# A change to a kernel

A Trainium2 kernel in raw Bass. Each change is traced through the code before it is run; then its result is given, and at the end why.

## The inputs

From the reference program:

~~~python
D_MODEL = 1024
BATCH = 1
SEQ = 512
DEPTH = 1
CHUNK = 64
Q_BLOCK = 128
POOL_WIDTH = D_MODEL // 2
POOL_WINDOWS = (2, 4, 8, 16)
N_POOL_GROUPS = len(POOL_WINDOWS)
POOL_GROUP = POOL_WIDTH // N_POOL_GROUPS
SB_HEAD_DIM = 64
SB_HEADS = (D_MODEL // 2) // SB_HEAD_DIM
SB_WIDTH = SB_HEADS * SB_HEAD_DIM
IN_WIDTH = POOL_WIDTH + 3 * SB_WIDTH
N_BRANCHES = 2
D_FF = 4 * D_MODEL
RMS_EPS = 1e-6
DEPTH_2 = 2
N_META = 16
N_A_LAYERS = DEPTH_2 // 2
N_B_LAYERS = DEPTH_2 - N_A_LAYERS
NORM_EPS = 1e-6
GDN_QK_HEADS = 8
GDN_V_HEADS = 16
GDN_DK = 128
GDN_DV = 128
GDN_CONV = 4
GDN_CHUNK = 64
GDN_QK_W = GDN_QK_HEADS * GDN_DK
GDN_V_W = GDN_V_HEADS * GDN_DV
GDN_CONV_W = 2 * GDN_QK_W + GDN_V_W
GDN_IN_W = GDN_CONV_W + GDN_V_W + 2 * GDN_V_HEADS
MLA_HEADS = 16
MLA_NOPE = 128
MLA_ROPE = 64
MLA_V = 128
MLA_Q_RANK = 256
MLA_KV_RANK = 128
MLA_QK = MLA_NOPE + MLA_ROPE
MLA_V_W = MLA_HEADS * MLA_V
MLA_IN_W = MLA_Q_RANK + MLA_V_W
ROPE_THETA = 10000.0
def setup_inputs(seed=0):
    out = dict(first_inputs(seed))
    for name, value in second_inputs(seed + 1).items():
        if name != "x":
            out[name + "_2"] = value
    return out
def setup_inputs(seed=0):
    import zlib
    import numpy as np
    out = dict(_drawn_inputs(seed))
    spreads = {}
    factors = {'pool_scale': 3.732,
     'b_gate': 8.0,
     'g_post_mix': 3.021,
     'g_pre_mlp': 3.278,
     'g_post_mlp': 3.426,
     'pre_norm_2': 2.696,
     'post_norm_2': 3.822,
     'gdn_out_norm_2': 5.064,
     'kv_norm_2': 5.725,
     'kv_latent_norm_2': 5.904,
     'mla_q_latent_norm_2': 8.0}
    for name, (base, spread) in spreads.items():
        noise = np.random.default_rng([zlib.crc32(name.encode()), seed]).standard_normal(out[name].shape)
        drawn = base * np.exp(spread * noise) if base else spread * noise
        out[name] = __import__('jax').numpy.asarray(drawn.astype(out[name].dtype))
    for name, factor in factors.items():
        out[name] = (out[name] * factor).astype(out[name].dtype)
    return out
~~~

## The kernel

This version passes the check below. Parts that the changes do not touch are left out, as marked.

~~~python
import concourse.bass as bass
import numpy as np
from concourse import mybir
from contextlib import ExitStack
F32 = mybir.dt.float32
FR = mybir.dt.float32r
BF16 = mybir.dt.bfloat16
ALU = mybir.AluOpType
ACT = mybir.ActivationFunctionType
AX = mybir.AxisListType
P = 128
D = 1024
KT = D // P
SEQ, META = 512, 16
T = META + SEQ
HALF = T // 2
PW = KT * P
RING = 4
AHEAD = 2
# ... lines 20 to 25 stand in the diff
P_GATE = P_PAIR + 16
P_BR = P_GATE + 12
P_OUT = P_BR + 8
P_FF = P_OUT + 8
P_GDN = P_FF + 64
P_KV = P_GDN + 64
P_MLA = P_KV + 5
PANELS = P_MLA + 48
STREAM = PANELS + AHEAD
NAMES = ("g_pre_mix", "pool_scale", "b_gate", "g_post_mix", "g_pre_mlp", "g_post_mlp",
         "pre_norm_0", "post_norm_0", "pre_norm_1", "post_norm_1", "kv_norm",
         "kv_latent_norm", "q_latent_norm", "out_norm", "eps", "inverse")
# ... lines 38 to 50 left out
def tokens(c):
    return (0, META) if c == 0 else (META + P * (c - 1), P)
def two(ap):
    return ap.rearrange("p (a b) -> p a b", a=2)
def build(nc, A, out):
    ctx = ExitStack()
    with ctx:
# ... lines 58 to 67 left out
        small = sb("small", 768)
        with nc.sbuf_tensor("wp_s", [P, 1024], FR) as wpt:
            wp_s = wpt[:].rearrange("p (h n) -> p h n", h=2)
        qs_f = sb("qs_f", 1024)
# ... lines 72 to 74 left out
        HS = sb("h_split", 2 * KT * T, FR)[:].rearrange("p (h k t) -> p h k t", h=2, k=KT)
        sm = sb("sm", 6 * CHUNKS * 16)[:].rearrange("p (a c n) -> p a c n", a=6, c=CHUNKS)
        smg = sb("smg", 6 * CHUNKS * HG)[:].rearrange("p (a c n) -> p a c n", a=6, c=CHUNKS)
# ... lines 78 to 80 left out
        F = sb("work", 9408)
        with nc.sbuf_tensor("y_split", [P, 2 * KT * T], FR) as yt:
            Y = yt[:].rearrange("p (h k t) -> p h k t", h=2, k=KT)
        OV = sb("ov", 2 * KT * T)
        with nc.sbuf_tensor("aux", [P, 3200], FR) as AUX:
            pass
        AX2 = sb("aux_f", 3200)
# ... lines 88 to 90 left out
        PS = ctx.enter_context(nc.psum_tensor("ps", [P, 8, 512], F32))
        def acc2(b):
            return PS[:, b:b + 2, 0:HALF]
# ... lines 94 to 122 left out
        QKV = F[:, KT * T:2 * KT * T].rearrange("p (k t) -> p k t", k=KT)
        xp = (OV[:, 0:3 + T], OV[:, 532:532 + 3 + T])
        cv = (OV[:, 1064:1064 + T], OV[:, 1592:1592 + T])
        ee = (OV[:, 2120:2120 + T], OV[:, 2648:2648 + T])
        l2s = (OV[:, 3176:3176 + T], OV[:, 3704:3704 + T])
        l2r = (OV[:, 4232:4232 + T], OV[:, 4760:4760 + T])
        def quad(t, at):
            return t[:, at:at + 512].rearrange("p (h n) -> p h n", h=HG)
        M = [quad(OV, 512 * c) for c in range(CHUNKS)]
        TN = [quad(OV, 2560 + 512 * c) for c in range(CHUNKS)]
        AT = [quad(OV, 5120 + 512 * c) for c in range(CHUNKS)]
        U = [quad(AX2, 512 * c) for c in range(CHUNKS)]
        S = quad(OV, 7680)
        E = quad(F, 8448)
# ... lines 137 to 143 stand in the diff
        VT = OV[:, 4224:4224 + 5 * 512].rearrange("p (c n) -> p c n", c=CHUNKS)
        PR = (OV[:, 0:T], OV[:, T:2 * T])
        PT = tuple(OV[:, 1100 + 640 * i:1740 + 640 * i].rearrange("p (c n) -> p c n", c=CHUNKS)
                   for i in range(2))
        rt = (OV[:, 2400:2400 + T], OV[:, 2930:2930 + T])
        rk = (OV[:, 3600:3600 + T], OV[:, 5000:5000 + T])
        ckv = AUX[:, 0:2 * T].rearrange("p (h t) -> p h t", h=2)
        cq = AUX[:, 2 * T:2 * T + 4 * SEQ].rearrange("p (h k t) -> p h k t", h=2, k=2)
        ba_e = OV[:, 3200:3440].rearrange("p (a c n) -> p a c n", a=3, c=CHUNKS)
        al_e = OV[:, 3440:3456]
        zm = (OV[:, 7000:7512], OV[:, 7512:8024])
        sems = {}
        def sem(name):
            if name not in sems:
                sems[name] = ctx.enter_context(nc.semaphore(name))
            return sems[name]
        landed = [sem(f"landed{i}") for i in range(RING)]
        hi_ready = sem("hi_ready")
        lo_ready = sem("lo_ready")
        used = sem("panel_used")
        def mat(i, n=P):
            return mats[0:n, i, 0:n]
        def col(name, i=0, n=P):
            return cols[0:n, COL[name] + i:COL[name] + i + 1]
        def turn(p, i, length):
            return p if i is None else p + i * length
        def split_high(act, p, i=None, length=0):
            s = p % RING
            rounds = 16 * (p // RING + 1)
            act.wait_ge(landed[s], rounds if i is None else rounds + i * (16 * length // RING))
            if p >= RING:
                act.wait_ge(used, turn(p - RING + 1, i, length))
            act.activation(wsp[:, s, 0, :], raw[:, s, :], ACT.Copy).then_inc(hi_ready, 1)
        def split_low(pool, p, i=None, length=0):
            s = p % RING
            pool.wait_ge(hi_ready, turn(p + 1, i, length))
            pool.tensor_tensor(wsp[:, s, 1, :], raw[:, s, :], wsp[:, s, 0, :].bitcast(F32),
                               ALU.subtract).then_inc(lo_ready, 1)
        def mm3(pe, o, wh, wl, xh, xl, start, stop):
            pe.matmul(o, wh, xh, start=start, stop=False)
            pe.matmul(o, wh, xl, start=False, stop=False)
            return pe.matmul(o, wl, xh, start=False, stop=stop)
# ... lines 186 to 190 left out
        def panel(p, kt):
            s = p % RING
            c = slice(kt * P, (kt + 1) * P)
            return wsp[:, s, 0, c], wsp[:, s, 1, c]
        def tile_512(pe, p, b, x, i=None, length=0, x_ready=None, signal=True):
            pe.wait_ge(lo_ready, turn(p + 1, i, length))
# ... lines 197 to 201 left out
            last.then_inc(used, 1)
        def tile_T(pe, p, b, x, i=None, length=0, x_ready=None):
            pe.wait_ge(lo_ready, turn(p + 1, i, length))
            for kt in range(KT):
                if x_ready is not None:
                    pe.wait_ge(*split_ready(x_ready, kt + 1))
                last = mm3t(pe, b, *panel(p, kt), x, kt, kt == 0, kt == KT - 1)
            last.then_inc(used, 1)
# ... lines 210 to 218 left out
        def norm_squares(act, tag, src, N, ready=None):
            for kt in range(KT):
                if ready is not None:
                    act.wait_ge(*ready(kt))
                if kt >= 2:
                    act.wait_ge(sem("norm_sum"), nth(tag, max(1, kt - 2), KT - 1))
                act.activation(N["sq"][kt % 2], src(kt), ACT.Square).then_inc(sem("norm_sq"), 1)
        def norm_sum(dve, tag, N):
            for kt in range(1, KT):
                dve.wait_ge(sem("norm_sq"), nth(tag, kt + 1))
                if kt > 1:
                    dve.wait_ge(sem("norm_sum"), nth(tag, kt - 1, KT - 1))
                dve.tensor_tensor(N["sum"], N["sq"][0] if kt == 1 else N["sum"], N["sq"][kt % 2],
                                  ALU.add).then_inc(sem("norm_sum"), 1)
        def norm_mean(pe, tag, N, wide, b=4, m=MEAN_D):
            pe.wait_ge(sem("norm_sum"), nth(tag, KT - 1, KT - 1))
# ... lines 235 to 240 left out
        def norm_rsqrt(act, tag, N, wide, b=4):
# ... lines 242 to 244 left out
            act.activation(dst, src, ACT.Ln, bias=col("eps")).then_inc(sem("norm_ln"), 1)
            act.wait_ge(sem("norm_ln"), nth(tag, 1, 1))
            act.activation(N["rs"], N["rs"], ACT.Exp, scale=-0.5).then_inc(sem("norm_rs"), 1)
# ... lines 248 to 281 left out
        def nth_z(g, t):
            return gst(g, 12, 16 + 8 + t + 1)
        def nth_mz(g, t):
            return gst(g, 4, 16 + 48 + t + 1)
        def clamp(dve, count, buf):
            dve.wait_ge(sem("sig_exp"), count)
            dve.tensor_scalar(buf, buf, BIG, None, ALU.min).then_inc(sem("sig_min"), 1)
        def sigmoid(act, count, buf, out_ap):
            act.wait_ge(sem("sig_min"), count)
            act.activation(buf, buf, ACT.Ln, bias=1.0).then_inc(sem("sig_ln"), 1)
            act.wait_ge(sem("sig_ln"), count)
            act.activation(out_ap, buf, ACT.Exp, scale=-1.0).then_inc(sem("sigmoid"), 1)
# ... lines 294 to 300 left out
        def gst(i, n, k):
            return i * n + k
# ... lines 303 to 367 left out
        def _(act):
# ... lines 369 to 397 left out
            with act.Fori(0, 4) as i:
# ... lines 399 to 408 left out
                   .then_inc(sem("sig_exp"), 1)
                sigmoid(act, i + 1, ge[0], gates[:, bass.ds(i, 1), :].rearrange("p a t -> p (a t)"))
                for j in range(2):
# ... lines 412 to 428 left out
                    for k in range(4):
                        st = 3 - k
                        act.wait_ge(sem("att_tri"), gst(i, 8, 4 * j + k + 1))
                        act.activation(aprob[:, TRI_OFF[st]:TRI_OFF[st] + SEQ - P * st],
                                       PS[:, 4 + st, P * st:SEQ], ACT.Exp).then_inc(sem("att_p"), 1)
                act.wait_ge(sem("att_pv"), gst(i, 2, 2))
                act.activation(Y[:, 0, bass.ds(4 + i, 1), REAL].rearrange("p a t -> p (a t)"),
                               PS[:, 3, :], ACT.Copy).then_inc(sem("o_hi"), 1)
            with act.Fori(0, 3) as i:
                for j in range(4):
                    b = j % 2
                    split_high(act, P_GATE + AHEAD + j, i, 4)
                    act.wait_ge(used, turn(P_GATE + j + 1, i, 4))
                    act.activation(ge[b], PS[:, b, :], ACT.Exp, scale=-1.0, bias=negb[:, bass.ds(4 + 4 * i + j, 1)])\
                       .then_inc(sem("sig_exp"), 1)
                    sigmoid(act, gst(i, 4, 4 + j + 1), ge[b],
                            gates[:, bass.ds(4 + 4 * i + j, 1), :].rearrange("p a t -> p (a t)"))
            with act.Fori(0, 2) as i:
                for j in range(4):
                    split_high(act, P_BR + AHEAD + j, i, 4)
                    act.wait_ge(sem("br_sum"), gst(i, 4, j + 1))
                    act.activation(HS[:, 0, bass.ds(4 * i + j, 1), REAL].rearrange("p a t -> p (a t)"),
                                   br_a[j % 2], ACT.Copy).then_inc(sem("br_hi"), 1)
# ... lines 452 to 459 left out
            with act.Fori(0, 4) as r:
                for m in range(8):
# ... lines 462 to 464 left out
                    act.wait_ge(used, turn(P_FF + m + 1, r, 16))
# ... lines 466 to 469 left out
                    act.activation(Y[:, 0, m, REAL], relu[b], ACT.Square).then_inc(sem("ff_hi"), 1)
# ... lines 471 to 479 left out
            act.activation(ba_e[:, 0, :, :], PS[:, 6, 0:160].rearrange("p (c n) -> p c n", c=CHUNKS)[:, :, 0:16],
                           ACT.Exp, scale=-1.0).then_inc(sem("ba_act"), 1)
            act.activation(al_e, rows_ab[:, 0:16], ACT.Exp).then_inc(sem("ba_act"), 1)
# ... lines 483 to 485 left out
            act.activation(ba_e[:, 2, :, :], ba_e[:, 2, :, :], ACT.Exp, scale=-1.0).then_inc(sem("ba_act"), 1)
            act.wait_ge(sem("ba_act"), 4)
            act.activation(ba_e[:, 2, :, :], ba_e[:, 2, :, :], ACT.Ln, bias=1.0).then_inc(sem("ba_act"), 1)
            act.wait_ge(sem("ba_pe"), 2)
            gcp = PS[:, 6, 0:160].rearrange("p (c a n) -> p c a n", c=CHUNKS, a=2)
            act.activation(sm[:, 2, :, :], gcp[:, :, 0, :], ACT.Copy).then_inc(sem("ba_act"), 1)
            act.activation(sm[:, 5, :, :], gcp[:, :, 1, :], ACT.Exp).then_inc(sem("ba_act"), 1)
            act.wait_ge(sem("ba_act"), 7)
            act.activation(sm[:, 3, :, :], sm[:, 2, :, :], ACT.Exp).then_inc(sem("ba_act"), 1)
            act.wait_ge(sem("ba_dve"), 7)
            act.activation(sm[:, 4, :, :], sm[:, 4, :, :], ACT.Exp).then_inc(sem("ba_act"), 1)
            with act.Fori(0, NG) as g:
                def lnexp(t):
                    sigmoid(act, nth_conv(g, t), ee[t % 2], ee[t % 2])
                for t in range(8):
                    split_high(act, P_GDN + AHEAD + t, g, 16)
                    act.wait_ge(used, turn(P_GDN + t + 1, g, 16))
# ... lines 503 to 511 left out
                    act.activation(ee[t % 2], cv[t % 2], ACT.Exp, scale=-1.0).then_inc(sem("sig_exp"), 1)
                lnexp(7)
                for t in range(4):
# ... lines 515 to 518 left out
                    act.activation(l2s[t % 2], QKV[:, t, :], ACT.Square).then_inc(sem("l2_sq"), 1)
# ... lines 520 to 525 left out
                    act.activation(l2r[t % 2], l2r[t % 2], ACT.Exp, scale=-0.5).then_inc(sem("l2_rs"), 1)
                for c in range(CHUNKS):
# ... lines 528 to 533 left out
                    act.activation(e, e, ACT.Exp, scale=-1.0).then_inc(sem("g_e"), 1)
                for s, (l, c) in enumerate(STEPS):
                    n = tokens(c)[1]
                    act.wait_ge(sem("g_q"), gst(g, NS, s + 1))
                    if s >= 2:
                        act.wait_ge(sem("g_d2"), gst(g, NS, s - 1))
                    rows = n // 2 if l == LEVELS - 1 else n
                    start = n // 2 if l == LEVELS - 1 else 0
# ... lines 542 to 584 stand in the diff
            norm_squares(act, "n4", lambda k: X[:, k, :], N2, ready=lambda k: added("nC", k + 1))
            norm_rsqrt(act, "n4", N2, True)
            norm_high(act, "n4", N2, hs(ALL))
            split_high(act, P_KV + AHEAD)
            act.wait_ge(used, P_KV + 1)
            act.activation(two(N2["sq"][0]), acc2(0), ACT.Square).then_inc(sem("lat_act"), 1)
            act.wait_ge(sem("lat_pe"), 1)
            act.activation(two(rt[0]), acc2(6), ACT.Ln, bias=col("eps")).then_inc(sem("lat_act"), 1)
            act.wait_ge(sem("lat_act"), 2)
            act.activation(rt[0], rt[0], ACT.Exp, scale=-0.5).then_inc(sem("lat_act"), 1)
            act.wait_ge(sem("lat_dve"), 1)
            act.activation(ckv[:, 0, :], rt[1], ACT.Copy).then_inc(sem("lat_act"), 1)
            split_high(act, P_KV + AHEAD + 1)
            split_high(act, P_KV + AHEAD + 2)
            act.wait_ge(used, P_KV + 3)
            norm_high(act, "n5", N2, hs(ALL))
            for t in range(2):
                split_high(act, P_KV + AHEAD + 3 + t)
                act.wait_ge(used, P_KV + 3 + t + 1)
                act.activation(N2r["sq"][t], PS[:, t, :], ACT.Square).then_inc(sem("lat_act"), 1)
            act.wait_ge(sem("lat_pe"), 2)
            act.activation(N2r["rs"], PS[:, 4, :], ACT.Ln, bias=col("eps")).then_inc(sem("lat_act"), 1)
            act.wait_ge(sem("lat_act"), 7)
            act.activation(N2r["rs"], N2r["rs"], ACT.Exp, scale=-0.5).then_inc(sem("lat_act"), 1)
            for t in range(2):
                act.wait_ge(sem("lat_dve"), 6 + 2 * t)
                act.activation(cq[:, 0, t, :], N2r["tmp"][t], ACT.Copy).then_inc(sem("lat_act"), 1)
            SCALE = float(192 ** -0.5)
            with act.Fori(0, NG) as g:
                split_high(act, P_MLA + AHEAD, g, 12)
                act.wait_ge(sem("m_kn"), g + 1)
                for h in range(HG):
                    act.activation(two(KN[:, h, :]), acc2(2 * h), ACT.Copy).then_inc(sem("kn_ev"), 1)
                split_high(act, P_MLA + AHEAD + 1, g, 12)
                act.wait_ge(used, turn(P_MLA + 2, g, 12))
# ... lines 620 to 650 left out
                for t in range(4):
                    split_high(act, P_MLA + AHEAD + 3 + t, g, 12)
                    c = gst(g, 4, t + 1)
                    act.wait_ge(used, turn(P_MLA + 3 + t + 1, g, 12))
                    if t >= 2:
                        act.wait_ge(sem("z_lo"), gst(g, 4, 16 + t - 1))
                    act.activation(zm[t % 2], PS[:, t % 2, :], ACT.Exp, scale=-1.0).then_inc(sem("sig_exp"), 1)
                    sigmoid(act, nth_mz(g, t), zm[t % 2], zm[t % 2])
                    act.wait_ge(sem("z_y"), 16 + c)
                    act.activation(Y[:, 0, t, REAL], zm[t % 2], ACT.Copy).then_inc(sem("z_hi"), 1)
# ... lines 661 to 665 left out
        def _(dve):
            def heads(ap, n, w):
                return ap.unsqueeze(2).to_broadcast([n, HG, w])
            def mat_h(i, n):
                return mats[0:n, i, 0:n].unsqueeze(1).to_broadcast([n, HG, n])
            def pairs(ap, n, w):
                return ap.unsqueeze(2).to_broadcast([n, 2, 2, w])
            def by_pair(ap):
                return ap.rearrange("p (a b) n -> p a b n", a=2)
            def bank(b, n, w, parts=HG):
                return PS[0:n, b, 0:parts * P].rearrange("p (h n) -> p h n", h=parts)[:, :, 0:w]
# ... lines 677 to 685 left out
            dve.tensor_tensor(wba_s[:, 1, :, :], wba_raw.rearrange("p (k n) -> p k n", k=KT),
                              wba_s[:, 0, :, :].bitcast(F32), ALU.subtract).then_inc(sem("wp_lo"), 1)
# ... lines 688 to 724 left out
            with dve.Fori(0, 4) as i:
# ... lines 726 to 742 left out
                dve.tensor_tensor(Y[:, 1, bass.ds(4 + i, 1), REAL].rearrange("p a t -> p (a t)"), PS[:, 3, :],
                                  Y[:, 0, bass.ds(4 + i, 1), REAL].rearrange("p a t -> p (a t)").bitcast(F32),
                                  ALU.subtract).then_inc(sem("o_lo"), 1)
# ... lines 746 to 748 left out
            dve.wait_ge(sem("sigmoid"), 16)
            with dve.Fori(0, 2) as i:
                for j in range(4):
# ... lines 752 to 754 left out
                    dve.wait_ge(used, turn(P_BR + j + 1, i, 4))
                    dve.tensor_tensor(br_a[b], PS[:, 2 * b, :], gate(0), ALU.mult).then_inc(sem("br_t"), 1)
# ... lines 757 to 760 left out
                    dve.tensor_tensor(br_a[b], br_a[b], br_b[b], ALU.add).then_inc(sem("br_sum"), 1)
# ... lines 762 to 766 left out
            with dve.Fori(0, 2) as i:
                for j in range(4):
                    dve.wait_ge(used, turn(P_OUT + j + 1, i, 4))
# ... lines 770 to 777 left out
            with dve.Fori(0, 4) as r:
                for m in range(8):
                    b, c = m % 2, gst(r, 8, m + 1)
                    dve.wait_ge(sem("ff_relu"), c)
                    dve.tensor_tensor(relu2[b], relu[b], relu[b], ALU.mult).then_inc(sem("ff_sq"), 1)
# ... lines 783 to 786 left out
                for m in range(8):
                    dve.wait_ge(used, turn(P_FF + 8 + m + 1, r, 16))
# ... lines 789 to 799 left out
            dve.tensor_tensor(ba_e[:, 1, :, :], ba[:, :, 16:32], dt_row, ALU.add).then_inc(sem("ba_dve"), 1)
            dve.tensor_scalar(ba_e[:, 0, :, :], ba_e[:, 0, :, :], 1.0, None, ALU.add).then_inc(sem("ba_dve"), 1)
# ... lines 802 to 805 left out
            dve.scalar_tensor_tensor(out=ba_e[:, 1, :, :], in0=ba_e[:, 1, :, :], scalar=0.0,
                                     in1=ba_e[:, 2, :, :], op0=ALU.max, op1=ALU.add).then_inc(sem("ba_dve"), 1)
            dve.wait_ge(sem("ba_dve"), 4)
            dve.wait_ge(sem("ba_act"), 2)
            dve.tensor_tensor(ba_e[:, 1, :, :], ba_e[:, 1, :, :],
                              al_e.unsqueeze(1).to_broadcast([P, CHUNKS, 16]), ALU.mult).then_inc(sem("ba_dve"), 1)
            dve.wait_ge(sem("ba_dve"), 5)
            dve.tensor_scalar(sm[:, 1, :, :], ba_e[:, 1, :, :], -1.0, None, ALU.mult).then_inc(sem("ba_dve"), 1)
# ... lines 814 to 818 left out
            dve.tensor_tensor(sm[:, 3, :, :], sm[:, 3, :, :], sm[:, 0, :, :], ALU.mult).then_inc(sem("ba_dve"), 1)
# ... lines 820 to 823 left out
            with dve.Fori(0, NG) as g:
# ... lines 825 to 832 left out
                def gated(t):
                    dve.wait_ge(sem("sigmoid"), nth_conv(g, t))
                    dve.tensor_tensor(QKV[:, t, :], cv[t % 2], ee[t % 2], ALU.mult).then_inc(sem("g_act"), 1)
                for t in range(8):
# ... lines 837 to 842 left out
                    for k in range(1, 4):
                        dve.wait_ge(sem("g_taps"), gst(g, 24, 3 * t + k))
                        dve.scalar_tensor_tensor(out=y, in0=x[:, k:k + T], scalar=cwg[:, 4 * t + k:4 * t + k + 1],
                                                 in1=y, op0=ALU.mult, op1=ALU.add)\
                           .then_inc(sem("g_taps") if k < 3 else sem("g_conv"), 1)
                    if t:
                        gated(t - 1)
                    clamp(dve, nth_conv(g, t), ee[t % 2])
                gated(7)
                for t in range(4):
                    dve.wait_ge(sem("l2_rs"), gst(g, 4, t + 1))
                    dve.wait_ge(sem("g_act"), gst(g, 8, 8))
# ... lines 855 to 861 stand in the diff
                    e = E[0:n, :, 0:n]
                    dve.wait_ge(sem("g_gr"), at)
                    if c:
                        dve.wait_ge(sem("g_at2"), at - 1)
                    dve.tensor_tensor(e, bank(4, n, n), heads(smg[0:n, 2, c, :], n, n), ALU.subtract)\
                       .then_inc(sem("g_d"), 1)
                    dve.wait_ge(sem("g_kk"), at)
                    dve.wait_ge(sem("g_e"), at)
                    kk = bank(5, n, n)
                    m, a = M[c][0:n, :, 0:n], AT[c][0:n, :, 0:n]
                    dve.tensor_tensor(by_pair(m), pairs(kk[:, 0:2, :], n, n), by_pair(e), ALU.mult)\
                       .then_inc(sem("g_m1"), 1)
                    dve.tensor_tensor(by_pair(a), pairs(kk[:, 2:4, :], n, n), by_pair(e), ALU.mult)\
# ... lines 875 to 878 left out
                    dve.tensor_tensor(a, a, mat_h(TRI_U, n), ALU.mult).then_inc(sem("g_at2"), 1)
# ... lines 880 to 889 left out
                for s in range(NS + 1):
                    if s < NS:
# ... lines 892 to 900 left out
                        u = joined(U[c][0:rows, :, 0:n], l, 1)
                        dve.tensor_tensor(u, u, joined(bank(2 + s % 2, rows, n), l, 1), ALU.subtract)\
                           .then_inc(sem("g_u"), 1)
                    if s - 1 in TURNED:
                        k = TURNED.index(s - 1)
                        l, c = STEPS[s - 1]
                        n = tokens(c)[1]
                        dve.wait_ge(sem("g_tr"), gst(g, NT, k + 1))
                        if k == 0:
# ... lines 910 to 961 stand in the diff
                    dve.wait_ge(sem("g_add"), gst(g, 8, m + 1))
                    dve.tensor_tensor(two(accT[:, m, :]), two(accT[:, m, :]), acc2(2 * (m % 2)), ALU.add)\
                       .then_inc(sem("g_add"), 1)
            norm_sum(dve, "nC", N2)
            norm_add(dve, "nC", lambda k: accT[:, k, :], "post_norm_0", N2, ALL)
            norm_sum(dve, "n4", N2)
            norm_apply(dve, "n4", lambda k: X[:, k, :], "kv_norm", N2, hs(ALL))
            dve.wait_ge(sem("lat_act"), 3)
            dve.scalar_tensor_tensor(out=two(rt[1]), in0=acc2(0), scalar=col("kv_latent_norm"), in1=two(rt[0]),
                                     op0=ALU.mult, op1=ALU.mult).then_inc(sem("lat_dve"), 1)
            dve.wait_ge(sem("lat_act"), 4)
            dve.tensor_tensor(ckv[:, 1, :], rt[1], ckv[:, 0, :].bitcast(F32), ALU.subtract)\
               .then_inc(sem("lat_dve"), 1)
            dve.wait_ge(used, P_KV + 3)
            dve.tensor_tensor(two(rk[0]), acc2(2), two(rope[:, 0, :]), ALU.mult).then_inc(sem("lat_dve"), 1)
            dve.tensor_tensor(two(rk[1]), acc2(4), two(rope[:, 1, :]), ALU.mult).then_inc(sem("lat_dve"), 1)
            dve.wait_ge(sem("lat_dve"), 4)
            dve.tensor_tensor(krope, rk[0], rk[1], ALU.add).then_inc(sem("lat_dve"), 1)
            norm_apply(dve, "n5", lambda k: X[:, k, :], "pre_norm_1", N2, hs(ALL), need="n4")
            for t in range(2):
                dve.wait_ge(sem("lat_act"), 8)
                dve.scalar_tensor_tensor(out=N2r["tmp"][t], in0=PS[:, t, :], scalar=col("q_latent_norm", t),
                                         in1=N2r["rs"], op0=ALU.mult, op1=ALU.mult).then_inc(sem("lat_dve"), 1)
# ... lines 985 to 989 left out
            with dve.Fori(0, NG) as g:
                dve.wait_ge(used, turn(P_MLA + 1, g, 12))
# ... lines 992 to 994 left out
                dve.wait_ge(used, turn(P_MLA + 3, g, 12))
# ... lines 996 to 1032 left out
                for t in range(4):
                    b, c = t % 2, gst(g, 4, t + 1)
                    clamp(dve, nth_mz(g, t), zm[b])
                    dve.wait_ge(sem("sigmoid"), nth_mz(g, t))
                    dve.tensor_tensor(zm[b], PS[:, b, :], zm[b], ALU.mult).then_inc(sem("z_silu"), 1)
                    dve.wait_ge(sem("z_silu"), 16 + c)
                    if t == 0:
                        dve.wait_ge(sem("m_oev"), gst(g, 16, 16))
                    dve.tensor_tensor(zm[b], QN[:, t, :], zm[b], ALU.mult).then_inc(sem("z_y"), 1)
                    dve.wait_ge(sem("z_hi"), 16 + c)
                    dve.tensor_tensor(Y[:, 1, t, REAL], zm[b], Y[:, 0, t, REAL].bitcast(F32), ALU.subtract)\
                       .then_inc(sem("z_lo"), 1)
                for m in range(8):
                    if m % 2 == 0:
                        dve.wait_ge(used, turn(P_MLA + 7 + m // 2 + 1, g, 12))
# ... lines 1048 to 1053 left out
        def _(pe):
            def quads(b, h, n, w):
                return PS[0:n, b, h * P:h * P + w]
# ... lines 1057 to 1118 left out
                    pe.wait_ge(sem("sig_exp"), gst(i, 4, 4 + j - 1))
                    tile_512(pe, P_GATE + j, j % 2, HS, i, 4)
            pe.wait_ge(sem("sig_exp"), 16)
# ... lines 1122 to 1167 left out
            with pe.Fori(0, NG) as g:
# ... lines 1169 to 1184 left out
                def decay_rows(b, c):
                    n = tokens(c)[1]
                    for h in range(HG):
                        last = pe.matmul(quads(b, h, P, n), smg[0:n, 1, c, h:h + 1].to_broadcast([n, P]),
                                         mat(TRI_U, n), start=True, stop=True)
                    return last
                for c in range(CHUNKS):
# ... lines 1192 to 1195 left out
                    decay_rows(4, c).then_inc(sem("g_gr"), 1)
# ... lines 1197 to 1245 left out
                for s, (l, c) in enumerate(STEPS):
# ... lines 1247 to 1256 left out
                    for h in range(HG):
                        last = pe.matmul(PS[first, s % 2, h * P + second.start:h * P + n],
                                         CL[s % 2][second, h, first], U[c][second, h, second],
                                         start=True, stop=True)
                    last.then_inc(sem("g_q"), 1)
                    if s:
                        join(s - 1)
                    if s - 2 in TURNED:
                        turn_u(s - 2)
                join(NS - 1)
                pe.wait_ge(sem("g_u"), gst(g, NS, NS))
                def norm_o(c):
# ... lines 1269 to 1330 stand in the diff
                        m = 2 * t + half
# ... lines 1332 to 1337 stand in the diff
            norm_mean(pe, "nC", N2, True)
            norm_mean(pe, "n4", N2, True)
            tile_T(pe, P_KV, 0, HS, x_ready="n4")
            pe.wait_ge(sem("lat_act"), 1)
            for a in range(2):
                last = pe.matmul(PS[:, 6 + a, 0:HALF], mat(MEAN_128), N2["sq"][0][:, a * HALF:(a + 1) * HALF],
                                 start=True, stop=True)
            last.then_inc(sem("lat_pe"), 1)
            pe.wait_ge(sem("norm_rs"), nth("n4", 1, 1))
            for t in range(2):
                tile_T(pe, P_KV + 1 + t, 2 + 2 * t, HS)
# ... lines 1349 to 1357 left out
            with pe.Fori(0, NG) as g:
                pe.wait_ge(sem("m_add"), gst(g, 8, 8))
                pe.wait_ge(lo_ready, turn(P_MLA + 1, g, 12))
# ... lines 1361 to 1372 left out
                last.then_inc(used, 1)
                for q in range(2):
                    pe.wait_ge(lo_ready, turn(P_MLA + 1 + q + 1, g, 12))
# ... lines 1376 to 1385 left out
                    last.then_inc(used, 1)
# ... lines 1387 to 1429 left out
                for t in range(4):
                    if t >= 2:
                        pe.wait_ge(sem("z_silu"), gst(g, 4, 16 + t - 1))
                    tile_512(pe, P_MLA + 3 + t, t % 2, HS, g, 12)
                pe.wait_ge(sem("z_lo"), gst(g, 4, 16 + 4))
                for t in range(4):
                    pe.wait_ge(lo_ready, turn(P_MLA + 7 + t + 1, g, 12))
# ... lines 1437 to 1443 left out
                    last.then_inc(used, 1)
                pe.wait_ge(lo_ready, turn(P_MLA + 12, g, 12))
                pe.wait_ge(sem("m_add"), gst(g, 8, 8 + 8))
                pe.matmul(PS[:, 7, 0:2], panel(P_MLA + 11, 0)[0], cq[:, 0, 0, 0:2],
                          start=True, stop=True).then_inc(used, 1)
# ... lines 1449 to 1543 left out
~~~

## The check

Each version is built for the chip and then run in the instruction-level simulator with its race detector on. The run must end, and the outputs must be finite and agree with the reference within bounds. A version can fail by a data race, a semaphore race, a deadlock, NaN or inf, wrong values, a read of memory that it has not written, or a refusal by the build. The simulator fills memory that was never written with NaN and refuses most reads of bytes that still belong to an earlier tile. The race detector takes semaphore waits and drains, with what follows from them, as order. Queue order serves between TensorE's matmuls and transposes, except in the row-tile case below; on another engine it does not order a compute instruction's write after an earlier compute instruction's read, whatever the distance. It also counts as data races, when nothing orders them, two engines on one PSUM bank and 32-partition quadrant, reads included; two matmuls from different row tiles of one tiling mode into one bank and quadrant; and two Pool instructions in which different Q7 cores both read or both write the same 16 partitions, the cores being counted from each operand's start partition. A wait on an engine's compute instruction covers its earlier compute instructions. Most reads of SBUF or PSUM bytes last written under another tensor's name are refused, padding included.

## Change 1, to the kernel above

~~~diff
--- before.py
+++ after.py
@@ -20,6 +20,7 @@
 NG = 4
 HG = 4
 CHUNKS = 5
+LATER = CHUNKS - 1
 BIG = 1.0e18
 P_U = 0
 P_PAIR = P_U + 4
@@ -137,7 +138,9 @@
         CL = (E, quad(AX2, 2560))
         QS = (quad(qs_f, 0), quad(qs_f, 512))
         VB, KD, R, VN, QD, SQO, RO = (quad(OV, 512 * i) for i in range(7))
-        zz = (OV[:, 8448 - 2 * T:8448 - T], OV[:, 8448 - T:8448])
+        SD = quad(OV, 4112)
+        zrow = (OV[:, 3584:3584 + T], qs_f[:, 0:T], F[:, 8448:8448 + T], AX2[:, 2560:2560 + T])
+        zsig = small[:, 0:T]
         KN = F[:, 4224:4224 + 4 * T].rearrange("p (h t) -> p h t", h=HG)
         QN = F[:, 6336:6336 + 4 * SEQ].rearrange("p (h t) -> p h t", h=HG)
         QR = F[:, 8384:8384 + 2 * SEQ].rearrange("p (h t) -> p h t", h=2)
@@ -542,43 +545,58 @@
                     act.activation(QS[s % 2][0:rows, :, start:n],
                                    PS[0:rows, s % 2, :].rearrange("p (h n) -> p h n", h=HG)[:, :, start:n],
                                    ACT.Copy).then_inc(sem("g_qs"), 1)
-                for c in range(CHUNKS):
-                    o, n = tokens(c)
+                def bank(b, w):
+                    return PS[:, b, :].rearrange("p (h n) -> p h n", h=HG)[:, :, 0:w]
+                def norm_o(c):
+                    n = tokens(c)[1]
                     at = gst(g, CHUNKS, c + 1)
-                    def bank(b, w=n):
-                        return PS[:, b, :].rearrange("p (h n) -> p h n", h=HG)[:, :, 0:w]
-                    act.wait_ge(sem("g_gr2"), at)
-                    if c:
-                        act.wait_ge(sem("g_o"), at - 1)
-                    act.activation(QD[:, :, 0:n], bank(2), ACT.Exp).then_inc(sem("g_eg"), 1)
-                    act.wait_ge(sem("g_vn"), at)
-                    if c:
-                        act.wait_ge(sem("g_su"), at - 1)
-                    act.activation(VN[0:n, :, :], PS[0:n, 4, :].rearrange("p (h n) -> p h n", h=HG),
-                                   ACT.Copy).then_inc(sem("g_vns"), 1)
-                    act.wait_ge(sem("g_o"), at)
-                    act.activation(SQO[:, :, 0:n], bank(5), ACT.Square).then_inc(sem("g_sqo"), 1)
                     act.wait_ge(sem("g_on"), at)
                     if c:
                         act.wait_ge(sem("g_store"), at - 1)
-                    act.activation(RO[:, :, 0:n], bank(7), ACT.Ln, bias=col("eps")).then_inc(sem("g_oln"), 1)
+                    act.activation(RO[:, :, 0:n], bank(2, n), ACT.Ln, bias=col("eps")).then_inc(sem("g_oln"), 1)
                     act.wait_ge(sem("g_oln"), at)
                     act.activation(RO[:, :, 0:n], RO[:, :, 0:n], ACT.Exp, scale=-0.5)\
                        .then_inc(sem("g_ro"), 1)
-                for t in range(4):
-                    split_high(act, P_GDN + AHEAD + 8 + t, g, 16)
-                    c = gst(g, 4, t + 1)
-                    act.wait_ge(used, turn(P_GDN + 8 + t + 1, g, 16))
-                    if t == 0:
-                        act.wait_ge(sem("g_store"), gst(g, CHUNKS, CHUNKS))
-                    if t >= 2:
-                        act.wait_ge(sem("z_lo"), gst(g, 4, t - 1))
-                    act.activation(two(zz[t % 2]), acc2(2 * (t % 2)), ACT.Exp, scale=-1.0)\
-                       .then_inc(sem("sig_exp"), 1)
-                    sigmoid(act, nth_z(g, t), zz[t % 2], zz[t % 2])
-                    act.wait_ge(sem("z_y"), c)
-                    act.activation(Y[:, 0, t, :], zz[t % 2], ACT.Copy).then_inc(sem("z_hi"), 1)
-                for t in range(4):
+                def exp_z(t):
+                    act.wait_ge(sem("z_copy"), gst(g, 4, t + 1))
+                    if t:
+                        act.wait_ge(sem("z_silu"), gst(g, 4, t))
+                    act.activation(zsig, zrow[t], ACT.Exp, scale=-1.0).then_inc(sem("sig_exp"), 1)
+                def sigmoid_z(t):
+                    sigmoid(act, nth_z(g, t), zsig, zsig)
+                def high_y(t):
+                    act.wait_ge(sem("z_y"), gst(g, 4, t + 1))
+                    act.activation(Y[:, 0, t, :], zrow[t], ACT.Copy).then_inc(sem("z_hi"), 1)
+                for c in range(CHUNKS):
+                    n = tokens(c)[1]
+                    at = gst(g, CHUNKS, c + 1)
+                    if c < 4:
+                        split_high(act, P_GDN + AHEAD + 8 + c, g, 16)
+                    if c:
+                        act.wait_ge(sem("g_gr2"), gst(g, LATER, c))
+                        if c > 1:
+                            act.wait_ge(sem("g_o"), at - 1)
+                        act.activation(QD[:, :, 0:n], bank(2, n), ACT.Exp).then_inc(sem("g_eg"), 1)
+                        norm_o(c - 1)
+                    act.wait_ge(sem("g_vn"), at)
+                    if c:
+                        act.wait_ge(sem("g_o"), at - 1)
+                    act.activation(VN[0:n, :, :], PS[0:n, 3, :].rearrange("p (h n) -> p h n", h=HG),
+                                   ACT.Copy).then_inc(sem("g_vns"), 1)
+                    if 1 <= c < 4:
+                        exp_z(c - 1)
+                    act.wait_ge(sem("g_o"), at)
+                    act.activation(SQO[:, :, 0:n], bank(4, n), ACT.Square).then_inc(sem("g_sqo"), 1)
+                    if 1 <= c < 4:
+                        sigmoid_z(c - 1)
+                split_high(act, P_GDN + AHEAD + 12, g, 16)
+                norm_o(CHUNKS - 1)
+                exp_z(3)
+                high_y(0)
+                sigmoid_z(3)
+                for t in range(1, 4):
+                    high_y(t)
+                for t in range(1, 4):
                     split_high(act, P_GDN + AHEAD + 12 + t, g, 16)
             norm_squares(act, "nC", lambda k: accT[:, k, :], N2, ready=lambda k: (sem("g_add"), 8 * (NG + 1)))
             norm_rsqrt(act, "nC", N2, True)
@@ -855,7 +873,6 @@
                     dve.scalar_tensor_tensor(out=QKV[:, t, :], in0=QKV[:, t, :],
                                              scalar=float(128 ** -0.5) if t < 2 else 1.0, in1=l2r[t % 2],
                                              op0=ALU.mult, op1=ALU.mult).then_inc(sem("l2_done"), 1)
-                dve.memset(S, 0.0).then_inc(sem("g_s"), 1)
                 for c in range(CHUNKS):
                     n = tokens(c)[1]
                     at = gst(g, CHUNKS, c + 1)
@@ -910,52 +927,87 @@
                             dve.wait_ge(sem("g_t0"), gst(g, CHUNKS, CHUNKS))
                         dve.tensor_copy(joined(TN[c][0:n, :, 0:n], l, 0), joined(bank(4 + k % 2, n, n), l, 0))\
                            .then_inc(sem("g_tn"), 1)
+                def store(c):
+                    o, n = tokens(c)
+                    dve.wait_ge(sem("g_ro"), gst(g, CHUNKS, c + 1))
+                    dve.tensor_tensor(QKV[:, 4:8, o:o + n], bank(4, P, n), RO[:, :, 0:n], ALU.mult)\
+                       .then_inc(sem("g_store"), 1)
+                def copy_z(t):
+                    dve.wait_ge(used, turn(P_GDN + 8 + t + 1, g, 16))
+                    dve.tensor_copy(two(zrow[t]), acc2(6)).then_inc(sem("z_copy"), 1)
+                def silu_z(t):
+                    dve.wait_ge(sem("z_copy"), gst(g, 4, t + 1))
+                    dve.wait_ge(sem("sigmoid"), nth_z(g, t))
+                    dve.tensor_tensor(zrow[t], zrow[t], zsig, ALU.mult).then_inc(sem("z_silu"), 1)
+                def gate_y(t):
+                    dve.wait_ge(sem("z_silu"), gst(g, 4, t + 1))
+                    dve.wait_ge(sem("g_store"), gst(g, CHUNKS, CHUNKS))
+                    dve.scalar_tensor_tensor(out=zrow[t], in0=QKV[:, 4 + t, :], scalar=col("out_norm"),
+                                             in1=zrow[t], op0=ALU.mult, op1=ALU.mult).then_inc(sem("z_y"), 1)
+                def low_y(t):
+                    dve.wait_ge(sem("z_hi"), gst(g, 4, t + 1))
+                    dve.tensor_tensor(Y[:, 1, t, :], zrow[t], Y[:, 0, t, :].bitcast(F32), ALU.subtract)\
+                       .then_inc(sem("z_lo"), 1)
                 for c in range(CHUNKS):
                     o, n = tokens(c)
-                    at = gst(g, CHUNKS, c + 1)
-                    if c:
-                        dve.wait_ge(sem("g_r"), at - 1)
+                    at, later = gst(g, CHUNKS, c + 1), gst(g, LATER, c)
+                    if c == 1:
+                        dve.wait_ge(sem("g_vn"), at - 1)
+                    if c > 1:
+                        dve.wait_ge(sem("g_r"), later - 1)
                     dve.wait_ge(sem("g_kt"), at)
                     dve.tensor_tensor(VB[0:n, :, :], bank(1, n, P), heads(smg[0:n, 0, c, :], n, P), ALU.mult)\
                        .then_inc(sem("g_vb"), 1)
                     if c:
-                        dve.wait_ge(sem("g_su"), at - 1)
-                    for q in range(2):
-                        dve.tensor_tensor(KD[0:n, 2 * q:2 * q + 2, :],
-                                          PS[0:n, 0, q * P:(q + 1) * P].unsqueeze(1).to_broadcast([n, 2, P]),
-                                          smg[0:n, 4, c, 2 * q:2 * q + 2].unsqueeze(2).to_broadcast([n, 2, P]),
-                                          ALU.mult).then_inc(sem("g_kd"), 1)
-                    dve.wait_ge(sem("g_eg"), at)
-                    dve.tensor_tensor(by_pair(QD[:, :, 0:n]), by_pair(QD[:, :, 0:n]),
-                                      pairs(QKV[:, 0:2, o:o + n], P, n), ALU.mult).then_inc(sem("g_qd"), 1)
-                    dve.wait_ge(sem("g_ks"), at)
-                    dve.tensor_tensor(R[0:n, :, :], bank(3, n, P), heads(smg[0:n, 3, c, :], n, P), ALU.mult)\
-                       .then_inc(sem("g_r1"), 1)
-                    dve.wait_ge(sem("g_r1"), at)
-                    dve.wait_ge(sem("g_vb"), at)
-                    dve.tensor_tensor(R[0:n, :, :], VB[0:n, :, :], R[0:n, :, :], ALU.subtract)\
-                       .then_inc(sem("g_r"), 1)
-                    dve.wait_ge(sem("g_su"), at)
-                    dve.wait_ge(sem("g_s"), gst(g, CHUNKS + 1, c + 1))
-                    dve.tensor_tensor(S, S, heads(smg[:, 5, c, :], P, P), ALU.mult).then_inc(sem("g_s1"), 1)
-                    dve.wait_ge(sem("g_s1"), at)
-                    dve.tensor_tensor(S, S, bank(6, P, P), ALU.add).then_inc(sem("g_s"), 1)
-                    dve.wait_ge(sem("g_ro"), at)
-                    dve.tensor_tensor(QKV[:, 4:8, o:o + n], bank(5, P, n), RO[:, :, 0:n], ALU.mult)\
-                       .then_inc(sem("g_store"), 1)
-                for t in range(4):
-                    b, c = t % 2, gst(g, 4, t + 1)
-                    clamp(dve, nth_z(g, t), zz[b])
-                    dve.wait_ge(sem("sigmoid"), nth_z(g, t))
-                    dve.tensor_tensor(two(zz[b]), acc2(2 * b), two(zz[b]), ALU.mult).then_inc(sem("z_silu"), 1)
-                    dve.wait_ge(sem("z_silu"), c)
-                    if t == 0:
-                        dve.wait_ge(sem("g_store"), gst(g, CHUNKS, CHUNKS))
-                    dve.scalar_tensor_tensor(out=zz[b], in0=QKV[:, 4 + t, :], scalar=col("out_norm"), in1=zz[b],
-                                             op0=ALU.mult, op1=ALU.mult).then_inc(sem("z_y"), 1)
-                    dve.wait_ge(sem("z_hi"), c)
-                    dve.tensor_tensor(Y[:, 1, t, :], zz[b], Y[:, 0, t, :].bitcast(F32), ALU.subtract)\
-                       .then_inc(sem("z_lo"), 1)
+                        dve.wait_ge(sem("g_ks"), later)
+                        dve.tensor_tensor(R[0:n, :, :], bank(3, n, P), heads(smg[0:n, 3, c, :], n, P), ALU.mult)\
+                           .then_inc(sem("g_r1"), 1)
+                        dve.wait_ge(sem("g_r1"), later)
+                        dve.wait_ge(sem("g_vb"), at)
+                        dve.tensor_tensor(R[0:n, :, :], VB[0:n, :, :], R[0:n, :, :], ALU.subtract)\
+                           .then_inc(sem("g_r"), 1)
+                    if c < LATER:
+                        if c:
+                            dve.wait_ge(sem("g_su"), later)
+                        for q in range(2):
+                            dve.tensor_tensor(KD[0:n, 2 * q:2 * q + 2, :],
+                                              PS[0:n, 0, q * P:(q + 1) * P].unsqueeze(1).to_broadcast([n, 2, P]),
+                                              smg[0:n, 4, c, 2 * q:2 * q + 2].unsqueeze(2).to_broadcast([n, 2, P]),
+                                              ALU.mult).then_inc(sem("g_kd"), 1)
+                    if c:
+                        if c < LATER:
+                            dve.wait_ge(sem("g_s"), later)
+                            dve.tensor_tensor(SD, S, heads(smg[:, 5, c, :], P, P), ALU.mult)\
+                               .then_inc(sem("g_s1"), 1)
+                        dve.wait_ge(sem("g_eg"), later)
+                        dve.tensor_tensor(by_pair(QD[:, :, 0:n]), by_pair(QD[:, :, 0:n]),
+                                          pairs(QKV[:, 0:2, o:o + n], P, n), ALU.mult).then_inc(sem("g_qd"), 1)
+                        store(c - 1)
+                    if c >= 2:
+                        silu_z(c - 2)
+                    if 1 <= c < 4:
+                        copy_z(c - 1)
+                    if c < LATER:
+                        dve.wait_ge(sem("g_su"), gst(g, LATER, c + 1))
+                        if c:
+                            dve.wait_ge(sem("g_s1"), gst(g, LATER - 1, c))
+                            dve.tensor_tensor(S, SD, bank(5, P, P), ALU.add).then_inc(sem("g_s"), 1)
+                        else:
+                            dve.tensor_copy(S, bank(5, P, P)).then_inc(sem("g_s"), 1)
+                    if 1 <= c < 4:
+                        clamp(dve, nth_z(g, c - 1), zsig)
+                store(CHUNKS - 1)
+                gate_y(0)
+                copy_z(3)
+                clamp(dve, nth_z(g, 3), zsig)
+                gate_y(1)
+                low_y(0)
+                gate_y(2)
+                low_y(1)
+                silu_z(3)
+                gate_y(3)
+                low_y(2)
+                low_y(3)
                 for m in range(8):
                     if m % 2 == 0:
                         dve.wait_ge(used, turn(P_GDN + 12 + m // 2 + 1, g, 16))
@@ -1269,62 +1321,80 @@
                     n = tokens(c)[1]
                     at = gst(g, CHUNKS, c + 1)
                     pe.wait_ge(sem("g_sqo"), at)
-                    if c:
-                        pe.wait_ge(sem("g_oln"), at - 1)
+                    if c < CHUNKS - 1:
+                        pe.wait_ge(sem("g_eg"), gst(g, LATER, c + 1))
                     for h in range(HG):
-                        last = pe.matmul(quads(7, h, P, n), mat(MEAN_128), SQO[:, h, 0:n], start=True, stop=True)
+                        last = pe.matmul(quads(2, h, P, n), mat(MEAN_128), SQO[:, h, 0:n], start=True, stop=True)
                     last.then_inc(sem("g_on"), 1)
+                def z_part(t, a, k0, k1):
+                    if a == 0:
+                        pe.wait_ge(lo_ready, turn(P_GDN + 8 + t + 1, g, 16))
+                        if t:
+                            pe.wait_ge(sem("z_copy"), gst(g, 4, t))
+                    for kt in range(k0, k1):
+                        c = slice(a * HALF, (a + 1) * HALF)
+                        last = mm3(pe, PS[:, 6 + a, 0:HALF], *panel(P_GDN + 8 + t, kt),
+                                   HS[:, 0, kt, c], HS[:, 1, kt, c], kt == 0, kt == KT - 1)
+                    if a == 1 and k1 == KT:
+                        last.then_inc(used, 1)
+                before = {0: (0, 0), 1: (0, 1), 2: (1, 0), 3: (2, 0), 4: (3, 0)}
+                after = {2: (1, 1), 3: (2, 1)}
                 for c in range(CHUNKS):
                     o, n = tokens(c)
-                    at = gst(g, CHUNKS, c + 1)
+                    at, later = gst(g, CHUNKS, c + 1), gst(g, LATER, c)
                     if c:
-                        pe.wait_ge(sem("g_kd"), gst(g, 2 * CHUNKS, 2 * c))
+                        pe.wait_ge(sem("g_kd"), gst(g, 2 * LATER, 2 * c))
                         pe.wait_ge(sem("g_vb"), at - 1)
-                    for q in range(2):
-                        pe.transpose(quads(0, q, n, P), QKV[:, 2 + q, o:o + n], mat(IDENT))
+                    if c < LATER:
+                        for q in range(2):
+                            pe.transpose(quads(0, q, n, P), QKV[:, 2 + q, o:o + n], mat(IDENT))
                     for h in range(HG):
                         last = pe.transpose(quads(1, h, n, P), QKV[:, 4 + h, o:o + n], mat(IDENT))
                     last.then_inc(sem("g_kt"), 1)
                     if c:
-                        pe.wait_ge(sem("g_eg"), at - 1)
-                    decay_rows(2, c).then_inc(sem("g_gr2"), 1)
-                    pe.wait_ge(sem("g_s"), gst(g, CHUNKS + 1, c + 1))
+                        if c > 1:
+                            pe.wait_ge(sem("g_oln"), at - 2)
+                        decay_rows(2, c).then_inc(sem("g_gr2"), 1)
+                        pe.wait_ge(sem("g_s"), later)
+                        pe.wait_ge(sem("g_vns"), at - 1)
+                        for q in range(2):
+                            last = pe.matmul(PS[0:n, 3, q * 256:(q + 1) * 256], QKV[:, 2 + q, o:o + n],
+                                             S[:, 2 * q:2 * q + 2, :], start=True, stop=True)
+                        last.then_inc(sem("g_ks"), 1)
+                        norm_o(c - 1)
+                    z_part(*before[c], 0, KT)
                     if c:
-                        pe.wait_ge(sem("g_r1"), at - 1)
-                    for q in range(2):
-                        last = pe.matmul(PS[0:n, 3, q * 256:(q + 1) * 256], QKV[:, 2 + q, o:o + n],
-                                         S[:, 2 * q:2 * q + 2, :], start=True, stop=True)
-                    last.then_inc(sem("g_ks"), 1)
-                    if c:
-                        norm_o(c - 1)
-                    pe.wait_ge(sem("g_r"), at)
-                    if c:
-                        pe.wait_ge(sem("g_vns"), at - 1)
+                        pe.wait_ge(sem("g_r"), later)
+                    else:
+                        pe.wait_ge(sem("g_vb"), at)
                     carry_wait(pe, n)
                     for h in range(HG):
-                        last = pe.matmul(quads(4, h, n, P), U[c][0:n, h, 0:n], R[0:n, h, :], start=True, stop=True)
+                        last = pe.matmul(quads(3, h, n, P), U[c][0:n, h, 0:n], (R if c else VB)[0:n, h, :],
+                                         start=True, stop=True)
                     last.then_inc(sem("g_vn"), 1)
+                    if c in after:
+                        z_part(*after[c], 0, KT)
+                    if c:
+                        pe.wait_ge(sem("g_qd"), later)
+                        pe.wait_ge(sem("g_store"), at - 1)
+                        for h in range(HG):
+                            pe.matmul(quads(4, h, P, n), S[:, h, :], QD[:, h, 0:n], start=h == 0, stop=False,
+                                      skip_group_check=True)
                     pe.wait_ge(sem("g_vns"), at)
-                    pe.wait_ge(sem("g_qd"), at)
-                    if c:
-                        pe.wait_ge(sem("g_store"), at - 1)
+                    if c < LATER:
+                        pe.wait_ge(sem("g_kd"), gst(g, 2 * LATER, 2 * c + 2))
+                        if c:
+                            pe.wait_ge(sem("g_s"), later)
+                        for h in range(HG):
+                            last = pe.matmul(quads(5, h, P, P), KD[0:n, h, :], VN[0:n, h, :], start=True, stop=True)
+                        last.then_inc(sem("g_su"), 1)
                     for h in range(HG):
-                        pe.matmul(quads(5, h, P, n), S[:, h, :], QD[:, h, 0:n], start=True, stop=False)
-                        last = pe.matmul(quads(5, h, P, n), VN[0:n, h, :], AT[c][0:n, h, 0:n],
-                                         start=False, stop=True)
+                        last = pe.matmul(quads(4, h, P, n), VN[0:n, h, :], AT[c][0:n, h, 0:n],
+                                         start=c == 0, stop=True, skip_group_check=True)
                     last.then_inc(sem("g_o"), 1)
-                    pe.wait_ge(sem("g_kd"), gst(g, 2 * CHUNKS, 2 * c + 2))
-                    for h in range(HG):
-                        last = pe.matmul(quads(6, h, P, P), KD[0:n, h, :], VN[0:n, h, :], start=True, stop=True)
-                    last.then_inc(sem("g_su"), 1)
+                z_part(3, 1, 0, 4)
                 norm_o(CHUNKS - 1)
-                for t in range(4):
-                    if t < 2:
-                        pe.wait_ge(sem("g_store"), gst(g, CHUNKS, CHUNKS))
-                    else:
-                        pe.wait_ge(sem("z_silu"), gst(g, 4, t - 1))
-                    tile_T(pe, P_GDN + 8 + t, 2 * (t % 2), HS, g, 16)
-                pe.wait_ge(sem("z_lo"), gst(g, 4, 4))
+                z_part(3, 1, 4, KT)
                 for t in range(4):
                     pe.wait_ge(lo_ready, turn(P_GDN + 12 + t + 1, g, 16))
                     for half in range(2):
@@ -1332,6 +1402,8 @@
                         if m >= 2:
                             pe.wait_ge(sem("g_add"), gst(g, 8, 8 + m - 1))
                         for kt in range(4):
+                            if m == 0:
+                                pe.wait_ge(sem("z_lo"), gst(g, 4, kt + 1))
                             last = mm3t(pe, 2 * half, *panel(P_GDN + 12 + t, 4 * half + kt), Y, kt,
                                         kt == 0, kt == 3)
                     last.then_inc(used, 1)
~~~

### Trace

1. The diff, hunk by hunk.
- Constants: `LATER = 4`.
- Buffers: `zz` goes. New: `SD` = OV 4112:4624, `zrow` = (OV 3584:4112, qs_f 0:528, F 8448:8976, AX2 2560:3088), `zsig` = small 0:528.
- ScalarE: z stage woven into the chunk loop; `g_gr2` counts LATER; VN read from bank 3, SQO from bank 4, RO from bank 2; new `z_copy`.
- VectorE: `memset(S)` removed; S built through SD from bank 5; `copy_z` reads banks 6, 7; tail reordered.
- TensorE: norm mean into bank 2, VN into 3, output into 4, state update into 5, `z_part` into 6, 7.
- Output projection: `z_lo` wait per `kt`, at `m == 0`.

2. Space. `zrow[0]` begins where RO ends (3584), SD ends at 4624, S is 7680:8192: disjoint. F 8976 ≤ 9408, AX2 3088 ≤ 3200, above U[4] (ends 2560). SD and `zrow[0]` lie inside TN (2560:5120). PE waits on the last `g_u` before chunk 0, and `copy_z(0)` follows `used` from a later matmul, so TensorE's reads of TN are finished. Each is written before it is read, under the same tensor name.

3. Are `zrow[1..3]` free? They overlay QS[0] and the first 16 columns of QS[1], E/CL[0], CL[1]. All copies follow `used` increments issued after the step loop's matmuls, and ScalarE's QS writes precede `g_u`. In the next group, E is written by DVE after `g_gr`; the tail's `low_y(2)` reads `zrow[2]` and PE waits `z_lo` 4g+4 before going on, so that write is ordered. The other uses of `small` are in lines left out; `zsig` is written by `exp_z` before any read here.

4. Counts per group. `g_gr2`, `g_eg`, `g_ks`, `g_r1`, `g_r`, `g_qd`: c=1..4, four, waited as `later` = 4g+c. `g_su`, `g_s`: c=0..3, four. `g_kd`: eight. `g_s1`: c=1..3, three, `gst(g,3,c)`. `used`: t=0 at c=1, t=1 after VN in c=2, t=2 in c=3, t=3 in the tail, in panel order. `sig_exp`, `sig_min`, `sigmoid` stay four in the z stage. The definition of `carry_wait` is left out. All printed counts agree.

5. Can the ring stall? `split_high` at chunk c handles panel offset 10+c and waits `used` ≥ offset 7+c, meaning panel 6+c is done. c=2 needs panel 8 (t=0, done in PE chunk 1); c=3 needs panel 9 (PE chunk 2, after `g_vn`); the tail's panel 14 needs panel 10. PE reaches these needing only earlier ScalarE work. PE `z_part(1,0)` in chunk 2 waits `z_copy` 1, issued in DVE chunk 1 after `store(0)`, which needs `g_ro` from ScalarE chunk 1. `z_part(3,0)` needs `copy_z(2)` in DVE chunk 3. No wait points forward.

6. Sigmoid chain, c=1. ScalarE: `exp_z(0)`, wait `g_o` 2, SQO, `sigmoid_z(0)` waiting `sig_min`. DVE clamps after the S update, which needs `g_su` 2, which needs `g_vns` 2, issued before `exp_z(0)`. `exp_z(1)` waits `z_silu` 1 from DVE chunk 2, so `zsig` is reused safely. Tail: `exp_z(3)`, `high_y(0)` needs `gate_y(0)`, issued before `copy_z(3)`; `silu_z(3)` follows `low_y(1)`, which waits `z_hi` 2, and ScalarE runs `sigmoid_z(3)` before `high_y(1)` needing only the clamp. The chain resolves.

7. Bank 2. PE `decay_rows(2,c)`, ACT Exp, PE `norm_o(c-1)` waits `g_eg` 4g+c, ACT Ln, next `decay_rows` waits `g_oln` at-2. For c=2: at-2 = 5g+1, the Ln of chunk 0. The tail `norm_o(4)` waits `g_sqo` 5g+5, issued on ScalarE after Ln(3), so covered. At c=1 the step loop's reads of bank 2 are closed by `g_u`.

8. Bank 3. The ks matmul waits `g_vns` at-1; the VN matmul waits `g_r`, behind `g_r1`. At c=0 it waits `g_vb`, with `g_u` earlier. Ordered both ways.

9. Bank 4. `S·QD` waits `g_store` at-1, which follows `g_ro` and hence SQO's read. `start=h == 0` clears the bank's bits on all quadrants; h=1..3 overwrite disjoint columns; the VN·AT matmuls add. The Trainium skill, PSUM — Partial Sum Buffer, names this as a working idiom. The interleaved starts go to bank 5. At c=0 every matmul starts and nothing accumulates. At c=0 the write must follow the last `tensor_copy` to TN from bank 4 or 5: PE waits `g_vns`, behind `g_vn`, behind `g_vb`, a later DVE instruction. Covered.

10. Banks 0, 1, 5. At chunk c, `g_kt` rises after the transposes; VB waits it, KD follows in the same DVE stream. Next transposes wait `g_kd` 2c and `g_vb`. At c=0 bank 0/1 reads by ScalarE precede `g_u`. Bank 5 rewrite waits `g_s` later. Banks 6, 7 at t=0 of a new group: `copy_z(3)` precedes `z_lo`, which PE awaited.

11. S and SD. DVE writes S after `g_su` 4g+c+1; that matmul is issued after the ks and `S·QD` reads, and the Trainium skill, TensorE: Matmul & The Clock Gate, states matmuls complete in program order. The read of S into SD is closed by `g_s1`. Rewriting SD at c+1 waits `g_s` later, covering the add. S·decay + update equals the old arithmetic, and c=0 with S zero gives R = VB, output VN·AT.

12. Same-engine write-after-read. VB at c=1 waits `g_vn` (PE read), at c>1 `g_r` later-1. R write at c: waits `g_ks`, PE-later than the VN matmul of c-1. KD write waits `g_su` later. QD write by ACT waits `g_o` at-1 for c>1; at c=1 QD overlays M[4], long consumed. VN write waits `g_o` at-1, after `g_su`. SQO(c) waits `g_o` at, PE-later than `norm_o(c-1)`. RO waits `g_store`.

13. `store(c-1)` writes QKV 4:8 columns of chunk c-1, read by transposes already finished; chunk c columns are disjoint. `gate_y` waits all stores.

14. Output projection, banks 0–3, lost the earlier `z_lo` 4. m=0, kt=0 waits `z_lo` 4g+1: `low_y(0)` follows VB(4), so banks 0, 1 are free. m=1 writes banks 2, 3 after `z_lo` 4g+4, behind `z_hi`, behind Ln(4) and VN(4). Y rows are waited per kt. The next group's first matmuls into banks follow these waits as before; its OV writes by DVE (`xp`, `cv`, up to l2r at 5288) against `low_y(0)`'s read of `zrow[0]` are ordered through `used`, behind `z_lo`.

15. Operands. Each DVE instruction has at most one PSUM input, all start at partition 0, and the `scalar_tensor_tensor` in `gate_y` has only SBUF operands. `skip_group_check` accompanies the split group.

16. No fault was found in the printed lines. The riskiest new access is `norm_o` writing bank 2 against ScalarE's decay Exp, closed by `pe.wait_ge(sem("g_eg"), gst(g, LATER, c + 1))`. Residual risk lies in `zsig` sharing `small` and in `carry_wait`, neither printed. The version is expected to pass.

Verdict before the run: it passes the check (chance of passing: 77 in 100).

### Result

The version passed the check.

## Why change 1 passed

A near version failed with a data race:

~~~text
PsumBankConflict: PSUM bank conflict (core 0): Activation READ(ps) and the earlier DVE READ(ps) both use PSUM bank 6, partitions 0-31, and nothing orders them: the earlier instruction is DVE instruction #558 and engine Activation is only synchronized with DVE instructions through #552.
Prior Instruction I-3617 : DVE TensorCopy wait:S[panel_used]>=R[DVE_tmp_3614] out=[dt.float32@ov_set+3584:[[8448, 128], [1, 528]]] in=[dt.float32@ps_set+3072:[[4096, 128], [512, 2], [1, 264]]]  update:S[z_copy]++1
[cut]
~~~

From that version to this one:

~~~diff
--- before.py
+++ after.py
@@ -559,8 +559,8 @@
                        .then_inc(sem("g_ro"), 1)
                 def exp_z(t):
-                    act.wait_ge(used, turn(P_GDN + 8 + t + 1, g, 16))
+                    act.wait_ge(sem("z_copy"), gst(g, 4, t + 1))
                     if t:
                         act.wait_ge(sem("z_silu"), gst(g, 4, t))
-                    act.activation(two(zsig), acc2(6), ACT.Exp, scale=-1.0).then_inc(sem("sig_exp"), 1)
+                    act.activation(zsig, zrow[t], ACT.Exp, scale=-1.0).then_inc(sem("sig_exp"), 1)
                 def sigmoid_z(t):
                     sigmoid(act, nth_z(g, t), zsig, zsig)
@@ -1331,5 +1331,4 @@
                         pe.wait_ge(lo_ready, turn(P_GDN + 8 + t + 1, g, 16))
                         if t:
-                            pe.wait_ge(sem("sig_exp"), nth_z(g, t - 1))
                             pe.wait_ge(sem("z_copy"), gst(g, 4, t))
                     for kt in range(k0, k1):
@@ -1380,5 +1379,5 @@
                         pe.wait_ge(sem("g_store"), at - 1)
                         for h in range(HG):
-                            pe.matmul(quads(4, h, P, n), S[:, h, :], QD[:, h, 0:n], start=True, stop=False,
+                            pe.matmul(quads(4, h, P, n), S[:, h, :], QD[:, h, 0:n], start=h == 0, stop=False,
                                       skip_group_check=True)
                     pe.wait_ge(sem("g_vns"), at)
~~~

The tightest place is banks 6 and 7, which `z_part` fills through `PS[:, 6 + a, 0:HALF]`. Both ScalarE and VectorE need that result. In this version only VectorE reads it: `dve.tensor_copy(two(zrow[t]), acc2(6))`, behind the `used` wait. ScalarE takes the SBUF copy, `act.activation(zsig, zrow[t], ACT.Exp, scale=-1.0)`, behind `act.wait_ge(sem("z_copy"), gst(g, 4, t + 1))`. TensorE rewrites the banks only after `pe.wait_ge(sem("z_copy"), gst(g, 4, t))`.

In the near version `exp_z` waited on `used` and read `acc2(6)` itself, so both engines were released by the same increment with no order between them. The message names the DVE side, I-3617, a TensorCopy into `ov_set+3584`, which is `zrow[0]`, from offset 3072 = 6 × 512, bank 6, and places the Activation read in bank 6 too; that read is `exp_z(0)`, the first ScalarE read of bank 6 in the chunk loop. ScalarE's last order with DVE there is `g_vn`, behind `g_r`, and `copy_z(0)` is the sixth DVE instruction after the `g_r` one (two KD, SD, QD, `store(0)`, the copy), as #552 and #558 are. The last hunk, `start=h == 0`, concerns accumulation in bank 4 and is not what the message reports.

The deciding rule is in the message and in the Trainium skill, PSUM — Partial Sum Buffer: two engines on one bank and quadrant collide even when both only read, and the readers mostly get wrong data. The kernel before the change also read the z banks from both engines, but its DVE read stood behind `dve.wait_ge(sem("sigmoid"), nth_z(g, t))`, which covers the Exp. The run settles the simulator's check; a chip is not run.

The trace in hindsight. No single step decided it: steps 7 to 10 and 14 closed the banks in turn. The place the near version exposes, two readers of bank 6, was not raised; step 10 checked banks 6 and 7 only against TensorE's rewrite, and step 16 ranked bank 2 riskiest.

Step 14 is false in giving the next group's OV writes up to `l2r` to DVE: of the buffers from `xp` up to `l2r`, those that overlap `zrow[0]` (3584:4112) are `l2s` (3176:4232), which the printed code writes on ScalarE, and `xp` and `cv` do not reach it. The order still holds, since ScalarE also waits on `used`, behind `z_lo`.

Steps 3 and 4 rested on left-out lines (`small`, `carry_wait`); steps 9 and 10 leaned on partly omitted step-loop code. The pass settles those doubts for the simulator.

To carry over. When a change interleaves a stage so that ScalarE and VectorE both consume one matmul result, list every reader of that PSUM bank and find the wait between the readers, since a shared wait on the producer does not order them. One engine copying to SBUF, with the other waiting on that copy's semaphore, closes it.
